# A change to a kernel

A Trainium2 kernel in raw Bass. Each change is traced through the code before it is run; then its result is given, and at the end why.

## The inputs

From the reference program:

~~~python
D_MODEL = 2048
BATCH = 1
SEQ = 256
DEPTH = 1
CHUNK = 64
HEAD_DIM = 128
D_MIX = D_MODEL
W_A = 6 * HEAD_DIM
W_B = 6 * HEAD_DIM
N_POOL_GROUPS = 4
POOL_WINDOWS = (2, 4, 8, 16)
G_C = HEAD_DIM
W_C = N_POOL_GROUPS * G_C
D_IN_TOT = 3 * W_A + 2 * W_B + W_C
K_SHORT = 3
K_CONFORMER = 31
K_FFN = 3
D_FF = 5632
RMS_EPS = 1e-6
LN_EPS = 1e-5
M_HEADS = 4
M_HEAD_DIM = 256
M_WIDTH = M_HEADS * M_HEAD_DIM
M_CHUNK = 128
CONV_WIDTH = 4
A_HEADS = 8
A_HEAD_DIM = 128
A_WIDTH = A_HEADS * A_HEAD_DIM
MOBA_BLOCK = 256
MOBA_TOPK = 3
Q_BLOCK = 128
ROPE_THETA = 10000.0
D_FF_2 = 4 * D_MODEL
NORM_EPS = 1e-6
SPLITS = (M_WIDTH, M_WIDTH, M_WIDTH, M_WIDTH, M_HEADS, M_HEADS,
          A_WIDTH, A_WIDTH, A_WIDTH, D_MODEL, D_MODEL)
IN_COLS = 4 * M_WIDTH + 2 * M_HEADS + 3 * A_WIDTH + 2 * D_MODEL
_drawn_inputs = setup_inputs
def setup_inputs(seed=0):
    out = dict(first_inputs(seed))
    for name, value in second_inputs(seed + 1).items():
        if name != "x":
            out[name + "_2"] = value
    return out
def setup_inputs(seed=0):
    import zlib
    import numpy as np
    out = dict(_drawn_inputs(seed))
    spreads = {}
    factors = {'conv_b_bias': 3.851,
     'ln_b_bias': 8.0,
     'conv_ffn_bias': 5.149,
     'conv_b_2': 8.0,
     'i_bias_2': 64.0}
    for name, (base, spread) in spreads.items():
        noise = np.random.default_rng([zlib.crc32(name.encode()), seed]).standard_normal(out[name].shape)
        drawn = base * np.exp(spread * noise) if base else spread * noise
        out[name] = __import__('jax').numpy.asarray(drawn.astype(out[name].dtype))
    for name, factor in factors.items():
        out[name] = (out[name] * factor).astype(out[name].dtype)
    return out
~~~

## The kernel

This version passes the check below. Parts that the changes do not touch are left out, as marked.

~~~python
def plan(shapes):
    off, at = {}, 0
    for name, n in shapes:
        off[name] = at
        at += n
    return off, at
PARAM_COLUMNS = [
    ("norm_mix_pre", 16), ("norm_mix_post", 16), ("norm_ffn_pre", 16), ("norm_ffn_post", 16),
    ("norm_mix_pre_2", 16), ("norm_mix_post_2", 16), ("norm_ffn_pre_2", 16), ("norm_ffn_post_2", 16),
    ("conv_a_w", 3 * 6), ("conv_b_w", 31 * 6), ("conv_b_bias", 6), ("ln_b_gain", 6), ("ln_b_bias", 6),
    ("pool_scale", 4), ("conv_ffn_w", 3 * 88), ("conv_ffn_bias", 88),
    ("conv_w_2", 4 * 16), ("conv_b_2", 16), ("mlstm_norm_2", 8), ("gate_bias", 2),
# ... lines 13 to 45 left out
def build(nc, xT, params, consts, positions, w_in, w_out, w_up, w_down,
# ... lines 47 to 53 left out
    T = 256
    D = 2048
    KT = D // 128
# ... lines 57 to 64 left out
    with ctx:
# ... lines 66 to 85 left out
        h_split = place("h_split", [128, KT, 2 * T], f32r)
# ... lines 87 to 92 left out
        squares = place("squares", [128, 2, 2, T])
        square_sum = place("square_sum", [128, 2, T])
        gate_pair = place("gate_pair", [128, 2, 2, T])
        root = place("root", [128, T])
        scale = place("scale", [128, T])
# ... lines 98 to 154 left out
        ps = ctx.enter_context(nc.psum_tensor("ps", [128, 8, 512], f32))
        def P(name, k=0, n=1):
            at = PARAM[name] + k
            return par[:, at:at + n] if isinstance(at, int) else par[:, bass.ds(at, n)]
        def K(name, k=0, n=1):
            return con[:, CONST[name] + k:CONST[name] + k + n]
        identity, ones = K("identity", 0, 128), K("ones", 0, 128)
        def bcast(row, tiles=2):
            return row.rearrange("p (a t) -> p a t", a=1).to_broadcast([128, tiles, T])
        def sem(name):
            return ctx.enter_context(nc.semaphore(name))
# ... lines 166 to 178 left out
            sem(n) for n in ("gains_loaded", "small_loaded", "pos_loaded", "forget_loaded", "stored"))
        cleared = sem("cleared")
# ... lines 181 to 186 stand in the diff
        floor_ready = sem("floor_ready")
        x_weighed = sem("x_weighed")
        x_settled = sem("x_settled")
# ... lines 190 to 192 left out
        root_ready = sem("root_ready")
        scale_ready = sem("scale_ready")
# ... lines 195 to 201 stand in the diff
        tanh_ready = sem("tanh_ready")
        glu_ready = sem("glu_ready")
# ... lines 204 to 251 left out
        m_gated = sem("m_gated")
# ... lines 253 to 271 left out
        (N_PRE1, N_LN, N_POST1, N_PREF1, N_POSTF1, N_PRE2, N_HEAD) = range(7)
        N_POST2, N_PREF2, N_POSTF2 = (N_HEAD + 4 + n for n in range(3))
        SUMMED = {e: n for n, e in enumerate(
            (N_PRE1, N_POST1, N_PREF1, N_POSTF1, N_PRE2, N_POST2, N_PREF2, N_POSTF2))}
        PRE = {e: n for n, e in enumerate((N_PRE1, N_PREF1, N_PRE2, N_PREF2))}
        POST = {e: n for n, e in enumerate((N_POST1, N_POSTF1, N_POST2, N_POSTF2))}
        NORM_BANK = {N_POSTF1: 0, N_POSTF2: 0, N_POST2: 5}
        FIRST_TWO = [(n % 2, n // 2) for n in range(8)]
        SUMMED_BEFORE = {e: max((f + 1 for f in (*SUMMED, N_LN) if f < e), default=0) for e in SUMMED}
# ... lines 281 to 298 stand in the diff
        def at_least(eng, s, value):
            if not isinstance(value, int) or value > 0:
                eng.wait_ge(s, value)
# ... lines 302 to 350 left out
        def ends_1(n, end):
            for c in range(17):
                o = n - last_of(lambda m: m, c)
                if 4 <= o <= 8:
# ... lines 355 to 361 stand in the diff
        def out_lasts(pieces):
            lasts = [pieces * (c + 1) - 1 for c in range(4)]
            if pieces == 6:
                lasts[0] = SHORT.index((0, 5))
            return lasts
        def out_ends(pieces, n):
            for c, last in enumerate(out_lasts(pieces)[:3]):
                if n - last in (4, 5):
                    return [(c, n - last - 4)]
            return []
# ... lines 372 to 374 left out
        CLOSING = {N_POST1: (4, 5, 6), N_POSTF1: (4, 5, 6), N_POST2: (6, 7, 3), N_POSTF2: (4, 5, 6)}
        def closing_tile(norm, t):
            bank, col = (CLOSING[norm][0], T * t) if t < 2 else (CLOSING[norm][t - 1], 0)
# ... lines 378 to 385 left out
        def tiles_of(bank):
            return ps[:, bank, :].rearrange("p (a t) -> p a t", a=2)
# ... lines 388 to 401 left out
        def _(sp):
# ... lines 403 to 458 left out
            sp.wait_ge(lo_ready, n.base * 2 + 2)
# ... lines 460 to 479 left out
            for g in range(4):
                with sp.Fori(1, 5) as i:
                    for b in range(4):
                        load(Step(M2 // 2 + 32 * g + b - 4, i, 4), w_up_2, 512 * b, i * 512 + (2048 * g - 512), 4)
# ... lines 484 to 494 stand in the diff
        def _(pe):
            def piece(n, p, kn, banks, rhs, pieces, need=None):
                (hi, lo), across = split_home(n), len(banks)
                pe.wait_ge(lo_ready, n.value(LO_CREDIT + 1))
                for kk in range(kn):
                    k = p * kn + kk
                    awaited = need(k) if need is not None else None
                    if awaited is not None:
# ... lines 503 to 518 left out
            def whole_piece(n, p, kn, banks, rhs, end, need=None):
                (hi, lo), across = split_home(n), 2 * len(banks)
                pe.wait_ge(lo_ready, n.value(LO_CREDIT + 1))
                for kk in range(kn):
                    k = p * kn + kk
                    awaited = need(k) if need is not None else None
# ... lines 525 to 584 left out
            def sum_norm(norm):
                pe.wait_ge(squares_added, ADDED_BEFORE[norm] + 8)
                sum_channels([square_sum[:, 0, :]], SUM_BANK[norm], stat_summed)
            def closing_chunk(norm, n, rhs, pieces, taken):
                for p in range(pieces - 1):
                    closing_piece(norm, n.plus(p), p, rhs, 2 * pieces - 1)
                total = ps[:, NORM_BANK.get(norm, 7), 0:T]
                pe.wait_ge(squares_added, ADDED_BEFORE[norm] + 6)
# ... lines 593 to 601 stand in the diff
                nc.tensor.matmul(total, ones, squares[:, 1, 1, :], start=False, stop=True).then_inc(stat_summed, 1)
            def gained(norm, pairs):
                return y_gained, 2 * GAINED * POST[norm] + 2 * pairs
# ... lines 605 to 613 left out
            def opened_by(norm):
                pe.wait_ge(opened, 2 * PRE[norm])
                pe.wait_ge(mean_ready, PRE[norm])
# ... lines 617 to 672 left out
            for g, n in enumerate(GROUPS1):
# ... lines 674 to 686 left out
                else:
                    with pe.Fori(0, 2) as i:
                        for c in range(2):
                            wide_chunk(Step(down1[g] + 2 * n * c, i, 4 * n), Step(qdown1[g] + 2 * c, i, 4), 4 * c,
                                       act_split, pieces=2 * n, need=need if c == 0 else None)
# ... lines 692 to 701 left out
            def mlstm(h, stage):
# ... lines 703 to 720 left out
                elif stage == 1:
                    pe.wait_ge(v_tok_ready, h + 1)
                    pe.wait_ge(s_ts_ready, h + 1)
                    for out, stationary in (((5, 0), lambda s: v_tok[:, s, 0:128]),
                                            ((5, T), lambda s: v_tok[:, s, 128:256]),
                                            ((6, 0), lambda s: ones)):
                        bank, col = out
# ... lines 728 to 781 left out
            def merge_chunks(i, between=lambda n: None):
                for c, first in enumerate(MERGE_FIRST):
                    pieces = 4 if c < 4 else 2
# ... lines 785 to 792 left out
            for c in range(3):
                if c == 2:
                    pe.wait_ge(*gained(N_POST2, 2))
# ... lines 796 to 798 left out
            pe.wait_ge(*gained(N_POST2, 4))
# ... lines 800 to 818 left out
            for c in range(3):
                wide_chunk(Step(M2 + 224 + 8 * c), Step(qM2 + 56 + 2 * c), 4 * (c % 2), act_split,
# ... lines 821 to 826 stand in the diff
                block_n = Step(n.base // 2, terms=tuple((i, r // 2) for i, r in n.terms))
# ... lines 828 to 839 left out
                nc.scalar.activation(split_home(n)[0], raw[:, slot, half:half + 1024], ACT.Copy).then_inc(hi_ready, 1)
            def low_copy(q, bank, last, tiles=2):
                act.wait_ge(piece_used, last.value(USED_CREDIT + 1))
                act.wait_ge(pair_combined, q.value(PAIR_CREDIT - 1))
                nc.scalar.activation(low[:, q.slot(2), 0:tiles, :], ps[:, bank:bank + tiles, T:2 * T],
                                     ACT.Copy).then_inc(low_ready, 1)
# ... lines 846 to 865 left out
            def take_root(norm, channels, times=1):
# ... lines 867 to 869 left out
                nc.scalar.activation(root[:, :], ps[:, NORM_BANK.get(norm, 7), 0:T], ACT.Sqrt, bias=eps,
                                     scale=times * times / channels).then_inc(root_ready, 1)
# ... lines 872 to 898 left out
            def chunk_end_1(c, o):
                kind, j = CHUNKS1[c]
                if o == 5 and kind == "gate":
                    act.wait_ge(first_combined, c + 1)
                    nc.scalar.activation(tanh_b[:, :, :], tanh_b[:, :, :], ACT.Tanh, scale=0.5).then_inc(tanh_ready, 1)
                elif o == 5 and kind == "v":
                    act.wait_ge(cv_ready, j + 1)
                    for t in range(2):
                        nc.scalar.activation(conv_a[:, t, :], cv[:, t, 2:2 + T], ACT.Copy,
                                             scale=P("conv_a_w", 12 + 2 * j + t)).then_inc(conv_a_started, 1)
                elif o == 7 and kind == "v":
                    act.wait_ge(a_mixed, j + 1)
                    nc.scalar.activation(act_split[:, 2 * j:2 * j + 2, 0:T], conv_a[:, :, :],
                                         ACT.Copy).then_inc(a_hi, 1)
            def layer_norm(n):
                def affine(j):
                    act.wait_ge(ln_scaled, j + 1)
                    for t in range(2 * j, 2 * j + 2):
                        nc.scalar.activation(conv_b[:, t, :], conv_b[:, t, :], ACT.Identity,
                                             scale=P("ln_b_gain", t), bias=P("ln_b_bias", t)).then_inc(ln_affine, 1)
                    act.wait_ge(ln_affine, 2 * j + 2)
                    nc.scalar.activation(ln_squares[:, 2 * j:2 * j + 2, :], conv_b[:, 2 * j:2 * j + 2, :], ACT.Tanh,
                                         scale=0.5).then_inc(ln_tanh, 1)
                def high(j):
                    act.wait_ge(ln_silu, j + 1)
                    nc.scalar.activation(act_split[:, 6 + 2 * j:8 + 2 * j, 0:T], conv_b[:, 2 * j:2 * j + 2, :],
                                         ACT.Copy, scale=0.5).then_inc(b_hi, 1)
                if n == SQUARE:
                    for j in range(3):
# ... lines 928 to 946 stand in the diff
                act.wait_ge(pool_summed, j + 1)
                for t in range(2):
                    k = 2 * j + t
                    nc.scalar.activation(act_split[:, 12 + k, 0:T], ps[:, 4 + j, T * t:T * t + T], ACT.Copy,
                                         scale=P("pool_scale", k)).then_inc(c_hi, 1)
# ... lines 952 to 967 left out
            def y_squares(norm, q, y):
                groups = len(GROUPS1) - 1 if norm == N_POSTF1 else len(GROUPS1) - 1 + 3
                square(norm, q, y_summed, 8 * (groups - 1) + q + 1, y[:, 2 * q:2 * q + 2, :])
                if q < GAINED:
                    act.wait_ge(squares_ready, 8 * SUMMED[norm] + q + 1)
                    gain_pair(norm, q, y, y[:, 2 * q:2 * q + 2, :])
            def gain_pair(norm, q, y, source):
                gain = {N_POST1: "norm_mix_post", N_POSTF1: "norm_ffn_post", N_POST2: "norm_mix_post_2",
                        N_POSTF2: "norm_ffn_post_2"}[norm]
                for t in range(2):
                    nc.scalar.activation(y[:, 2 * q + t, :], source[:, t, :], ACT.Copy, scale=P(gain, 2 * q + t)
                                         ).then_inc(y_gained, 1)
# ... lines 980 to 987 left out
            def last_mix(n0, norm, next_piece):
# ... lines 989 to 992 left out
                square_last(norm, ((half_summed, 2 * POST[norm] + 2), (piece_used, n0 + 31 + USED_CREDIT + 1)),
                            (closing_tile(norm, 2), closing_tile(norm, 3)))
            def out_product(n0, q0, pieces, norm, y, before):
                for n in range(4 * pieces):
                    split(Step(n0 + n))
# ... lines 998 to 1004 stand in the diff
                if next_piece is not None:
                    for p in range(5):
                        split(Step(next_piece + p))
                summed = 8 * (len(GROUPS1) - 2 + (3 if norm == N_POSTF2 else 0)) + 7
# ... lines 1009 to 1022 left out
            def start_conv(chunk, r, half, out):
                for t in range(2):
                    k = chunk.times(4).value(44 * half + 2 * r + t)
                    nc.scalar.activation(out[:, 2 * r + t, :], up_in[:, 2 * r + t, 2:2 + T], ACT.Identity,
                                         scale=P("conv_ffn_w", 2 * 88 + k), bias=P("conv_ffn_bias", k)
                                         ).then_inc(conv_started, 1)
            def gate_end(n0, q0, chunk, p):
# ... lines 1030 to 1036 left out
                if p in (6, 7):
                    r = p - 6
                    act.wait_ge(conv_done, chunk.times(2).value(r + 1))
                    pair = slice(2 * r, 2 * r + 2)
                    nc.scalar.activation(gate_tanh[:, pair, :], gate_conv[:, pair, :], ACT.Tanh,
                                         scale=0.5).then_inc(gate_ready, 1)
            def val_end(n0, q0, chunk, first, p):
# ... lines 1044 to 1050 left out
                if p in (6, 7):
# ... lines 1052 to 1054 left out
                    nc.scalar.activation(act_split[:, at2(k), 0:T], gate_conv[:, 2 * r:2 * r + 2, :], ACT.Copy,
                                         scale=0.5).then_inc(unit_hi, 1)
# ... lines 1057 to 1084 left out
            for g, n in enumerate(GROUPS1):
# ... lines 1086 to 1093 left out
                out_product(down1[g], qdown1[g], 2 * n, N_POSTF1 if last else None, y, before=lambda p: val_end(
                    Step(up1[g] + 16 * (n - 1)), Step(qup1[g] + 4 * (n - 1)), Step(first + n - 1), first, p))
                first += n
# ... lines 1097 to 1105 stand in the diff
                    nc.scalar.activation(row_g[0:4, :], row_g[0:4, :], ACT.Exp, scale=-1.0).then_inc(row_step, 1)
                    act.wait_ge(row_step, 2)
                    nc.scalar.activation(row_g[0:4, :], row_g[0:4, :], ACT.Ln, bias=ones[0:4, 0:1]
                                         ).then_inc(row_step, 1)
            def rope_tables():
                act.wait_ge(angle_ready, 1)
                nc.scalar.activation(sin[:, :], cos[:, :], ACT.Sin, scale=K("sign")).then_inc(table_step, 1)
# ... lines 1113 to 1117 left out
            def chunk_end_2(c, o):
# ... lines 1119 to 1122 left out
                elif o == 5 and kind in ("q", "k"):
# ... lines 1124 to 1130 left out
                    for t in range(2):
                        k = 8 * is_k + 2 * h + t
                        nc.scalar.activation(out[:, t, :], qk_in[:, t, 3:3 + T], ACT.Identity,
                                             scale=P("conv_w_2", 48 + k), bias=P("conv_b_2", k)
# ... lines 1135 to 1143 left out
            def mlstm(h, stage):
# ... lines 1145 to 1161 left out
                else:
                    act.wait_ge(m_gated, h + 1)
                    for t in range(2):
                        nc.scalar.activation(act_split[:, 2 * h + t, 0:T], h_m[:, t, :], ACT.Copy,
                                             scale=P("mlstm_norm_2", 2 * h + t)).then_inc(m_hi, 1)
            def attention(t, stage):
                if stage == 0:
# ... lines 1169 to 1171 left out
                    nc.scalar.activation(v_tok[:, t % 2, :], ps[:, 5, 0:T], ACT.Copy).then_inc(a_v_ready, 1)
# ... lines 1173 to 1178 left out
                elif stage == 2:
                    act.wait_ge(prob_turned, t + 1)
                    at_least(act, a_valued, t)
                    nc.scalar.activation(prob_t[:, :], ps[:, 6, 0:384], ACT.Copy).then_inc(prob_t_ready, 1)
                else:
                    act.wait_ge(a_valued, t + 1)
                    nc.scalar.activation(act_split[:, 8 + t, 0:T], ps[:, 7, 0:T], ACT.Copy).then_inc(a_hi_2, 1)
# ... lines 1186 to 1192 stand in the diff
                    if r in M_ACT:
                        mlstm(h, M_ACT.index(r))
# ... lines 1195 to 1199 left out
            for n in range(7, 4 * 28):
                if n > 7:
                    split(Step(piece2(n)))
                else:
                    act.wait_ge(forget_loaded, 16)
                    split(Step(G2))
# ... lines 1206 to 1212 stand in the diff
                q = turn.times(8).plus(qY2 + c)
                if o == 4:
                    low_copy(q, 2 * ((c + 1) % 2), turn.times(24).plus(Y2 + MERGE_LAST[c]))
                elif o == 5 and c < 4:
                    gate = (gate_pair, squares)[c // 2][:, c % 2, :, :]
                    combined(q)
                    nc.scalar.activation(gate, gate, ACT.Tanh, scale=0.5).then_inc(merge_tanh, 1)
                elif o == 5 and c % 2:
                    j = turn.times(2).plus(c // 2 - 2)
                    act.wait_ge(merge_summed, j.value(1))
                    nc.scalar.activation(merged[:, at2(j.times(2).value()), 0:T], scaled[:, 0, :, :],
                                         ACT.Copy, scale=0.5).then_inc(merge_hi, 1)
# ... lines 1225 to 1235 left out
            def relu_end(g, c, p):
                n, q = M2 + 64 * g + 8 * c, qM2 + 16 * g + 2 * c
                late = int(g == 0 and c == 0)
                if p - late in (4, 5):
                    r = p - late - 4
                    act.wait_ge(units_ready, 22 + 8 * g + 2 * c + r + 1)
                    nc.scalar.activation(act_split[:, 4 * c + 2 * r:4 * c + 2 * r + 2, 0:T],
                                         gate_conv[:, 2 * r:2 * r + 2, :], ACT.Copy).then_inc(unit_hi, 1)
                if p in (3, 4) and not late:
                    low_copy(Step(q + p - 3), 4 * (c % 2) + 2 * (p - 3), Step(n + 7))
            for g in range(4):
# ... lines 1247 to 1259 left out
                out_product(M2 + 64 * g + 32, qM2 + 16 * g + 8, 8, N_POSTF2 if g == 3 else None, y,
                            before=lambda p: relu_end(g, 3, p))
            last_chunk(N_POSTF2, y)
            act.wait_ge(squares_ready, 8 * SUMMED[N_POSTF2] + 8)
# ... lines 1264 to 1269 stand in the diff
            nc.gpsimd.memset(cv[:, :, 0:2], 0.0).then_inc(cleared, 1)
            nc.gpsimd.memset(pool_in[:, :, 0:16], 0.0).then_inc(cleared, 1)
            def sum_squares(norm):
                at_least(pool, stat_summed, SUMMED_BEFORE[norm])
                for q in range(1, 8 if norm in PRE else 6):
                    pool.wait_ge(squares_ready, 8 * SUMMED[norm] + q + 1)
                    if q > 1:
                        pool.wait_ge(squares_added, ADDED_BEFORE[norm] + q - 1)
                    nc.gpsimd.tensor_tensor(square_sum[:, :, :],
                                            square_sum[:, :, :] if q > 1 else squares[:, 0, :, :],
                                            squares[:, q % 2, :, :], ALU.add).then_inc(squares_added, 1)
                pool.wait_ge(squares_added, ADDED_BEFORE[norm] + (7 if norm in PRE else 5))
# ... lines 1282 to 1287 stand in the diff
                    pool.wait_ge(piece_used, USED_CREDIT + M1 + 2)
                    nc.gpsimd.memset(up_in[:, :, 0:2], 0.0).then_inc(cleared, 1)
# ... lines 1290 to 1305 stand in the diff
                def __init__(self):
# ... lines 1307 to 1319 left out
            def tt(out, a, b, op):
                return nc.vector.tensor_tensor(out, a, b, op)
            def stt(out, a, scalar, b, op0, op1):
                return nc.vector.scalar_tensor_tensor(out=out, in0=a, scalar=scalar, in1=b, op0=op0, op1=op1)
            def split(n):
# ... lines 1325 to 1328 left out
                tt(lo, raw[:, slot, half:half + 1024], hi.bitcast(f32), ALU.subtract).then_inc(lo_ready, 1)
# ... lines 1330 to 1342 left out
            def low_half(out, value, scale, high):
                return stt(out, value, scale, high.bitcast(f32), ALU.mult, ALU.subtract)
            def make_scale(norm, out=scale):
                dve.wait_ge(root_ready, norm + 1)
                nc.vector.reciprocal(out[:, :], root[:, :]).then_inc(scale_ready, 1)
                dve.wait_ge(scale_ready, ROOTS[norm] + 1)
            def make_floor(post):
                stt(pre_scale[:, :], root[:, :], 1e-6, root[:, :], ALU.mult, ALU.mult).then_inc(floor_ready, 1)
            def take_mean(norm):
                dve.wait_ge(floor_ready, PRE[norm])
                dve.wait_ge(stat_summed, norm + 1)
                stt(pre_scale[:, :], ps[:, SUM_BANK[norm], 0:T], 1 / D, pre_scale[:, :], ALU.mult, ALU.add).then_inc(mean_ready, 1)
            def add_squares(norm, *pairs):
                for q in pairs:
                    dve.wait_ge(squares_ready, 8 * SUMMED[norm] + q + 1)
# ... lines 1358 to 1365 left out
            def take_opened(norm, r, out):
                dve.wait_ge(piece_used, {N_PREF1: M1 + 7, N_PRE2: W2 + 6 + r, N_PREF2: M2 + 7}[norm] + USED_CREDIT + 1)
                tt(out, tiles_of(r), bcast(pre_scale[:, :]), ALU.mult).then_inc(opened, 1)
            def make_pre_scale(norm):
# ... lines 1370 to 1378 stand in the diff
                   ).then_inc(vector_step, steps.one())
            def weigh(k, tiles):
                tt(x[:, k:k + tiles, :], x[:, k:k + tiles, :], bcast(root[:, :], tiles), ALU.mult
                   ).then_inc(x_weighed, tiles)
            def add_y(post, y, gain, k, tiles):
                dve.wait_ge(x_weighed, 16 * POST[post] + k + tiles)
                if k < 2 * GAINED:
                    dve.wait_ge(y_gained, 2 * GAINED * POST[post] + k + tiles)
                    tt(x[:, k:k + tiles, :], x[:, k:k + tiles, :], y[:, k:k + tiles, :], ALU.add
                       ).then_inc(x_ready, tiles)
                else:
                    for t in range(k, k + tiles):
                        last = y[:, t, :]
                        if post in MIX_BANKS:
                            last = closing_tile(post, t - 12)
                        stt(x[:, t, :], last, P(gain, t), x[:, t, :], ALU.mult, ALU.add).then_inc(x_ready, 1)
            def finish_pair(q):
                dve.wait_ge(vector_step, steps.all(but=int(q < 7)))
# ... lines 1397 to 1406 stand in the diff
            for i in range(4):
                dve.wait_ge(x_loaded[i], 16)
                for q in (2 * i, 2 * i + 1):
                    pre_pair(N_PRE1, "norm_mix_pre", q)
# ... lines 1411 to 1487 left out
            def layer_norm(n):
                def pair(j):
# ... lines 1490 to 1494 left out
                def low_b(j):
                    dve.wait_ge(b_hi, j + 1)
                    low_half(act_split[:, 6 + 2 * j:8 + 2 * j, T:2 * T], pair(j), 0.5,
                             act_split[:, 6 + 2 * j:8 + 2 * j, 0:T]).then_inc(b_split, 1)
                if n == CENTER:
                    dve.wait_ge(mean_summed, 1)
                    for j in range(3):
                        stt(pair(j), bcast(ps[:, 6, 0:T]), -1 / 768, pair(j), ALU.mult, ALU.add).then_inc(centered, 1)
                elif n == VAR_FOLD:
# ... lines 1504 to 1508 left out
                    tt(square_sum[:, :, :], square_sum[:, :, :], ln_squares[:, 4:6, :], ALU.add).then_inc(ln_folded, 1)
                elif n == VAR_SCALE:
                    make_scale(N_LN)
# ... lines 1512 to 1524 stand in the diff
                dve.wait_ge(c_hi, 2 * j + 2)
                for t in range(2):
                    k = 2 * j + t
                    last = low_half(act_split[:, 12 + k, T:2 * T], ps[:, 4 + j, T * t:T * t + T], P("pool_scale", k),
# ... lines 1529 to 1552 left out
            def out_product(n0, q0, pieces, g, y, before, settled=None):
                for n in range(4 * pieces):
                    split(Step(n0 + n))
                    before(n)
                    for c, r in out_ends(pieces, n):
                        y_pair(g, Step(q0 + 2 * c + r), 4 * (c % 2) + 2 * r, y, 2 * c + r)
                    if settled is not None and n == 8:
# ... lines 1560 to 1565 stand in the diff
                        split(Step(next_piece + p))
                dve.wait_ge(half_summed, 2 * POST[post] + 1)
# ... lines 1568 to 1573 stand in the diff
                    split(Step(next_piece + 4))
            def post_and_pre(post, y, post_gain, pre, pre_gain, next_piece):
                at_least(dve, x_settled, 8 * POST[post])
                dve.wait_ge(root_ready, post + 1)
                for k in range(2):
# ... lines 1579 to 1587 stand in the diff
                make_floor(post)
            for n in range(32):
                split(Step(O1 + n))
# ... lines 1591 to 1596 stand in the diff
                    for t in range(2 * r, 2 * r + 2):
                        weight = P("conv_ffn_w", chunk.times(4).value(88 * k + 44 * half + t))
# ... lines 1599 to 1619 left out
            def val_end(q0, chunk, first, p):
# ... lines 1621 to 1623 left out
                if p in (5, 6):
# ... lines 1625 to 1627 left out
                    pair = slice(2 * r, 2 * r + 2)
# ... lines 1629 to 1706 left out
            def angles():
# ... lines 1708 to 1717 left out
                for part in TURN_PARTS:
                    dve.wait_ge(vector_step, steps.all())
                    stt(angle, turns, -part, angle, ALU.mult, ALU.add).then_inc(vector_step, steps.one())
# ... lines 1721 to 1727 left out
            def chunk_end_2(c, o):
                kind, h = CHUNKS2[c]
                q, bank = Step(pair2(c)), 2 * ((c + 1) % 2)
                is_k = int(kind in ("k", "ak"))
                if o == 4:
                    if kind in ("q", "k"):
                        at_least(dve, qk_convolved, 2 * h + is_k)
                        if c > 1:
                            combine(q, bank, qk_in[:, :, 3:3 + T], by=pre_scale)
                        else:
                            take_opened(N_PRE2, c, qk_in[:, :, 3:3 + T])
                    elif kind == "v":
                        at_least(dve, m_scored, h)
                        combine(q, bank, v_m[:, :, :], by=pre_scale)
                    elif kind == "o":
                        combine(q, bank, o_m[:, :, :], by=pre_scale)
                    else:
                        at_least(dve, a_scored, 2 * h)
                        combine(q, bank, {"aq": a_q, "ak": a_k, "av": a_v}[kind][:, :, :], by=pre_scale)
                elif o == 6 and kind in ("q", "k"):
# ... lines 1748 to 1817 left out
            def attention(t, stage):
# ... lines 1819 to 1843 left out
                else:
                    dve.wait_ge(a_hi_2, t + 1)
                    tt(act_split[:, 8 + t, T:2 * T], ps[:, 7, 0:T], act_split[:, 8 + t, 0:T].bitcast(f32),
# ... lines 1847 to 1857 stand in the diff
                    if r in M_DVE:
                        mlstm(h, M_DVE.index(r))
# ... lines 1860 to 1865 left out
            for n in range(7, 4 * 28):
                if n > 7:
                    split(Step(piece2(n)))
                else:
                    split(Step(G2))
                    add_squares(N_PRE2, 1, 2, 3)
                    split(Step(G2 + 1))
# ... lines 1873 to 1884 stand in the diff
                bank = 2 * ((c + 1) % 2)
                if c < 4:
                    if o == 4:
                        combine(q, bank, (gate_pair, squares)[c // 2][:, c % 2, :, :], by=pre_scale)
                    return
                half, branch = c // 2 - 2, c % 2
                if o == 4:
# ... lines 1892 to 1899 left out
                    if branch:
                        dve.wait_ge(vector_step, steps.all())
                        tt(scaled[:, 0, :, :], scaled[:, 0, :, :], out, ALU.add).then_inc(merge_summed, 1)
# ... lines 1903 to 1917 left out
            for n in range(32):
                split(Step(O2 + n))
# ... lines 1920 to 1925 stand in the diff
                if p - late in (4, 5):
# ... lines 1927 to 1955 left out
                out_product(M2 + 64 * g + 32, qM2 + 16 * g + 8, 8, g, y, settled=None if g else N_PREF2,
                            before=lambda p: relu_end(g, 3, p))
# ... lines 1958 to 1966 stand in the diff
                finish_pair(q)
# ... lines 1968 to 2020 left out
~~~

## The check

Each version is built for the chip and then run in the instruction-level simulator with its race detector on. The run must end, and the outputs must be finite and agree with the reference within bounds. A version can fail by a data race, a semaphore race, a deadlock, NaN or inf, wrong values, a read of memory that it has not written, or a refusal by the build. The simulator fills memory that was never written with NaN and refuses most reads of bytes that still belong to an earlier tile.

## Change 1, to the kernel above

~~~diff
--- before.py
+++ after.py
@@ -181,6 +181,7 @@
         squares_ready = sem("squares_ready")
         squares_added = sem("squares_added")
         half_summed = sem("half_summed")
+        pair_folded = sem("pair_folded")
         mean_ready = sem("mean_ready")
         table_loaded = sem("table_loaded")
         pre_scaled = sem("pre_scaled")
@@ -195,7 +196,8 @@
         x_ready = sem("x_ready")
         y_gained = sem("y_gained")
         y_scaled = sem("y_scaled")
-        pool_x_ready = sem("pool_x_ready")
+        sum_ready = sem("sum_ready")
+        sum_taken = sem("sum_taken")
         norm_hi = sem("norm_hi")
         h_ready = sem("h_ready")
         vector_step = sem("vector_step")
@@ -281,18 +283,18 @@
         ADDED_BEFORE = {e: sum(8 if f in PRE else 6 for f in SUMMED if f < e) for e in SUMMED}
         ROOTS = {e: n for n, e in enumerate(
             (N_PRE1, N_LN, N_POST1, N_POSTF1, *(N_HEAD + h for h in range(4)), N_POST2, N_POSTF2))}
-        M_PE, M_ACT, M_DVE = (0, 5, 10), (3, 4, 8, 10, 13, 15), (3, 5, 9, 14, 16)
+        M_PE, M_ACT, M_DVE = (4, 9, 14), (7, 8, 12, 14, 17, 19), (7, 9, 13, 18, 20)
         A_PE = ((2, 6, 9), (4, 9, 12))
         A_ACT, A_DVE = ((5, 6, 9, 12), (7, 8, 12, 15)), ((5, 7, 13), (7, 9, 16))
-        GATE_COLUMNS = 14
+        GATE_COLUMNS = 19
         BOUNDARY_SPLITS = {3: 5, 5: 6, 6: 7}
         SUM_BANK = {N_PRE1: 7, N_PREF1: 2, N_PRE2: 7, N_PREF2: 2}
         GAINED = 6
-        POOL_PAIRS = 3
+        SUMMED_PAIRS = {0: 7, 1: 1, 2: 2}
         TAPS_FROM, TAPS_OVER = 14, 61
         TAP_END = [TAPS_FROM + (31 * j + 30) * TAPS_OVER // 93 for j in range(3)]
-        MEAN_SUM, CENTER, SQUARE, VAR_SUM, VAR_FOLD, VAR_ROOT, VAR_SCALE = (
-            TAP_END[2] + d for d in (0, 2, 2, 2, 3, 3, 4))
+        MEAN_SUM, CENTER, SQUARE, VAR_SUM, VAR_FOLD, VAR_ROOT, VAR_SCALE, AFFINE, SILU = (
+            TAP_END[2] + d for d in (0, 3, 3, 2, 4, 5, 5, 6, 7))
         ROUND = 1.5 * 2.0 ** 23
         PI_BELOW = 3.1415925
         TURN_PARTS = turn_parts()
@@ -355,7 +357,7 @@
                     end(c, o)
         def ends_2(n, end):
             for c in range(28):
-                o = n - {0: 6, 1: 8}.get(c, 4 * c + 3)
+                o = n - {0: 7, 1: 8}.get(c, 4 * c + 3)
                 if 4 <= o <= 8:
                     end(c, o)
         SHORT = [(0, 0), (0, 1), (0, 2), (0, 3), (1, 0), (1, 1), (1, 2), (1, 3), (0, 4), (0, 5), (1, 4), (1, 5)]
@@ -484,11 +486,11 @@
                 with sp.Fori(1, 5) as i:
                     for b in range(4):
                         load(Step(M2 // 2 + 32 * g + 16 + b - 4, i, 4), w_down_2, 2048 * g + 512 * b, i * 512 - 512, 4)
-            for q in (3, 0, 4, 1, 5, 6, 2, 7):
-                if q < POOL_PAIRS:
-                    sp.wait_ge(pool_x_ready, q + 1)
+            for q in (0, 1, 3, 2, 4, 5, 6, 7):
+                if q in SUMMED_PAIRS:
+                    sp.wait_ge(sum_taken, q + 1)
                 else:
-                    sp.wait_ge(x_ready, 16 * POST[N_POSTF2] + q - POOL_PAIRS + 1)
+                    sp.wait_ge(x_ready, 16 * POST[N_POSTF2] + q - len(SUMMED_PAIRS) + 1)
                 sp.dma_start(outT[:, 2 * q:2 * q + 2, :], x[:, 2 * q:2 * q + 2, :]).then_inc(stored, 16)
             sp.wait_ge(stored, 8 * 16)
         @block.tensor
@@ -593,9 +595,8 @@
                 pe.wait_ge(*taken)
                 nc.tensor.matmul(total, ones, square_sum[:, 0, :], start=True, stop=False)
                 last_piece(norm, n.plus(pieces - 1), pieces - 1, rhs)
-                pe.wait_ge(squares_ready, 8 * SUMMED[norm] + 7)
-                for t in range(2):
-                    nc.tensor.matmul(total, ones, squares[:, 0, t, :], start=False, stop=False)
+                pe.wait_ge(pair_folded, POST[norm] + 1)
+                nc.tensor.matmul(total, ones, squares[:, 0, 0, :], start=False, stop=False)
                 pe.wait_ge(closing_squared, POST[norm] + 1)
                 nc.tensor.matmul(total, ones, squares[:, 1, 0, :], start=False, stop=False)
                 pe.wait_ge(squares_ready, 8 * SUMMED[norm] + 8)
@@ -821,6 +822,14 @@
                            need=units_2(3) if c == 0 else None)
             pe.wait_ge(pair_combined, PAIR_CREDIT + qM2 + 60)
             closing_chunk(N_POSTF2, Step(M2 + 248), act_split, 8, (pair_combined, PAIR_CREDIT + qM2 + 62))
+            pe.wait_ge(x_settled, 24)
+            for q, bank in SUMMED_PAIRS.items():
+                nc.tensor.matmul(ps[:, bank, :], identity, x[:, 2 * q:2 * q + 2, :].rearrange("p a t -> p (a t)"),
+                                 start=True, stop=False)
+            for q, bank in SUMMED_PAIRS.items():
+                pe.wait_ge(y_scaled, q + 1)
+                nc.tensor.matmul(ps[:, bank, :], identity, y[:, 2 * q:2 * q + 2, :].rearrange("p a t -> p (a t)"),
+                                 start=False, stop=True).then_inc(sum_ready, 1)
         @block.scalar
         def _(act):
             def split(n):
@@ -928,19 +937,20 @@
                         act.wait_ge(centered, j + 1)
                         nc.scalar.activation(ln_squares[:, 2 * j:2 * j + 2, :], conv_b[:, 2 * j:2 * j + 2, :],
                                              ACT.Square).then_inc(ln_squared, 1)
+                elif n == TAP_END[2] + 1:
                     at_least(act, scale_ready, ROOTS[N_LN])
                     nc.scalar.activation(root[:, 0:1], ones[:, 0:1], ACT.Sqrt).then_inc(table_loaded, 1)
                     act.wait_ge(table_loaded, 1)
                 elif n == VAR_ROOT:
                     take_root(N_LN, 768)
                     nc.scalar.activation(tanh_b[:, 0, 0:1], ones[:, 0:1], ACT.Tanh).then_inc(table_loaded, 1)
-                elif n == VAR_SCALE:
+                elif n == AFFINE:
                     affine(0)
                     affine(1)
-                elif n == VAR_SCALE + 1:
+                elif n == SILU:
                     affine(2)
                     high(0)
-                elif n == VAR_SCALE + 2:
+                elif n == SILU + 1:
                     high(1)
                     high(2)
             def pool_end(j):
@@ -998,7 +1008,8 @@
                     before(n)
                     for c, r in out_ends(pieces, n):
                         wide_end(Step(q0 + 2 * c), 4 * (c % 2), Step(n0 + out_lasts(pieces)[c]), r)
-                        if norm is not None:
+                    if norm is not None:
+                        for c, r in out_ends(pieces, n - 1):
                             y_squares(norm, 2 * c + r, y)
             def last_chunk(norm, y, next_piece=None):
                 load_table(norm)
@@ -1097,9 +1108,9 @@
             last_chunk(N_POSTF1, y, W2)
             post_and_pre(N_POSTF1, N_PRE2, "norm_mix_pre_2", W2)
             def gate_rows(n):
-                if n == 11:
+                if n == 13:
                     low_copy(Step(qG2), 4, Step(G2 + 1), tiles=1)
-                elif n == 12:
+                elif n == 15:
                     act.wait_ge(rows_split, 1)
                     nc.scalar.activation(row_g[0:4, :], row_f[0:4, :], ACT.Abs).then_inc(row_step, 1)
                     act.wait_ge(row_step, 1)
@@ -1186,7 +1197,7 @@
             def second_mixer(n):
                 ends_2(n, chunk_end_2)
                 gate_rows(n)
-                if n == 15:
+                if n == 45:
                     rope_tables()
                 for h in range(4):
                     r = n - 16 * (h + 1)
@@ -1206,7 +1217,7 @@
                     square_pre(N_PRE2, 6)
                     square_pre(N_PRE2, 7)
                     split(Step(G2 + 1))
-                if n == 9:
+                if n == 10:
                     take_pre_root(N_PRE2)
                 second_mixer(n)
             def merge_end(c, turn, o):
@@ -1264,6 +1275,9 @@
             gain_pair(N_POSTF2, 6, y, y[:, 12:14, :])
             take_root(N_POSTF2, D)
             gain_pair(N_POSTF2, 7, y, y[:, 14:16, :])
+            for q, bank in SUMMED_PAIRS.items():
+                act.wait_ge(sum_ready, q + 1)
+                nc.scalar.activation(x[:, 2 * q:2 * q + 2, :], tiles_of(bank), ACT.Copy).then_inc(sum_taken, 1)
         @block.gpsimd
         def _(pool):
             nc.gpsimd.memset(glu[:, :, 0:30], 0.0).then_inc(cleared, 1)
@@ -1282,6 +1296,8 @@
                 nc.gpsimd.tensor_tensor(square_sum[:, 0, :], square_sum[:, 0, :], square_sum[:, 1, :], ALU.add
                                         ).then_inc(squares_added, 1)
             for norm in SUMMED:
+                if norm == N_POST2:
+                    pool.wait_ge(x_settled, 16)
                 if norm == N_PRE1 or norm in POST:
                     sum_squares(norm)
                 if norm == N_POST1:
@@ -1290,16 +1306,6 @@
                 elif norm == N_PRE2:
                     pool.wait_ge(x_ready, 16 * (POST[N_POSTF1] + 1))
                     nc.gpsimd.memset(qk_in[:, :, 0:3], 0.0).then_inc(cleared, 1)
-            pool.wait_ge(scale_ready, ROOTS[N_POSTF2] + 1)
-            pool.wait_ge(x_settled, 24)
-            for q in range(POOL_PAIRS):
-                pair = slice(2 * q, 2 * q + 2)
-                pool.wait_ge(y_gained, 2 * GAINED * POST[N_POSTF2] + 2 * q + 2)
-                nc.gpsimd.tensor_tensor(y[:, pair, :], y[:, pair, :], bcast(scale[:, :]), ALU.mult
-                                        ).then_inc(y_scaled, 1)
-                pool.wait_ge(y_scaled, q + 1)
-                nc.gpsimd.tensor_tensor(x[:, pair, :], x[:, pair, :], y[:, pair, :], ALU.add
-                                        ).then_inc(pool_x_ready, 1)
         @block.vector
         def _(dve):
             class Taken:
@@ -1370,9 +1376,9 @@
                 dve.wait_ge(root_ready, norm + 1)
                 nc.vector.reciprocal(pre_scale[:, :], pre_scale[:, :]).then_inc(pre_scaled, 1)
                 dve.wait_ge(pre_scaled, PRE[norm])
-            def settle_pair(norm, q):
+            def settle_pair(norm, q, by=scale):
                 dve.wait_ge(squares_ready, 8 * SUMMED[norm] + q + 1)
-                tt(x[:, 2 * q:2 * q + 2, :], x[:, 2 * q:2 * q + 2, :], bcast(scale[:, :]), ALU.mult
+                tt(x[:, 2 * q:2 * q + 2, :], x[:, 2 * q:2 * q + 2, :], bcast(by[:, :]), ALU.mult
                    ).then_inc(x_settled, 1)
             def scale_pair(y, q):
                 tt(y[:, 2 * q:2 * q + 2, :], y[:, 2 * q:2 * q + 2, :], bcast(scale[:, :]), ALU.mult
@@ -1397,10 +1403,12 @@
                 dve.wait_ge(y_gained, 2 * GAINED * POST[N_POSTF2] + 2 * q + 2)
                 tt(x[:, 2 * q:2 * q + 2, :], x[:, 2 * q:2 * q + 2, :], y[:, 2 * q:2 * q + 2, :], ALU.add
                    ).then_inc(x_ready, 1)
+            def pre_tile(norm, gain, k):
+                dve.wait_ge(norm_hi, 16 * PRE[norm] + k + 1)
+                low_half(h_split[:, k, T:2 * T], x[:, k, :], P(gain, k), h_split[:, k, 0:T]).then_inc(h_ready, 1)
             def pre_pair(norm, gain, q):
                 for k in range(2 * q, 2 * q + 2):
-                    dve.wait_ge(norm_hi, 16 * PRE[norm] + k + 1)
-                    low_half(h_split[:, k, T:2 * T], x[:, k, :], P(gain, k), h_split[:, k, 0:T]).then_inc(h_ready, 1)
+                    pre_tile(norm, gain, k)
             dve.sem_inc(lo_ready, LO_CREDIT)
             dve.sem_inc(pair_combined, PAIR_CREDIT)
             dve.wait_ge(gains_loaded, 16)
@@ -1512,13 +1520,13 @@
                     for j in range(3):
                         dve.wait_ge(ln_squared, j + 1)
                         tt(pair(j), pair(j), bcast(scale[:, :]), ALU.mult).then_inc(ln_scaled, 1)
-                elif n == VAR_SCALE + 1:
+                elif n == SILU:
                     silu(0)
                     silu(1)
-                elif n == VAR_SCALE + 2:
+                elif n == SILU + 1:
+                    low_b(0)
                     silu(2)
-                    low_b(0)
-                elif n == VAR_SCALE + 3:
+                elif n == SILU + 2:
                     low_b(1)
                     low_b(2)
             def pool_end(j):
@@ -1560,6 +1568,9 @@
                         make_scale(settled - 1)
                     if settled is not None and 10 <= n < 26 and n % 2 == 0:
                         settle_pair(settled, (n - 10) // 2)
+            def fold_pair(post):
+                dve.wait_ge(squares_ready, 8 * SUMMED[post] + 7)
+                tt(squares[:, 0, 0, :], squares[:, 0, 0, :], squares[:, 0, 1, :], ALU.add).then_inc(pair_folded, 1)
             def last_chunk(post, y, end, next_piece=None):
                 if next_piece is not None:
                     for p in range(4):
@@ -1568,6 +1579,7 @@
                 tt(y[:, 12:14, :], tiles_of(CLOSING[post][0]), y[:, 12:14, :], ALU.add).then_inc(y_summed, 1)
                 dve.wait_ge(half_summed, 2 * POST[post] + 2)
                 tt(y[:, 14, :], closing_tile(post, 2), y[:, 14, :], ALU.add).then_inc(closing_added, 1)
+                fold_pair(post)
                 dve.wait_ge(piece_used, end + USED_CREDIT + 1)
                 tt(y[:, 15, :], closing_tile(post, 3), y[:, 15, :], ALU.add).then_inc(y_summed, 1)
                 if next_piece is not None:
@@ -1579,9 +1591,15 @@
                     weigh(k, 1)
                     add_y(post, y, post_gain, k, 1)
                 for q in range(8):
-                    pre_pair(pre, pre_gain, q)
+                    if q == 0:
+                        pre_tile(pre, pre_gain, 0)
                     if q < 7:
                         weigh(2 * q + 2, 2)
+                    if q == 0:
+                        pre_tile(pre, pre_gain, 1)
+                    else:
+                        pre_pair(pre, pre_gain, q)
+                    if q < 7:
                         add_y(post, y, post_gain, 2 * q + 2, 2)
                     if q in BOUNDARY_SPLITS:
                         split(Step(next_piece + BOUNDARY_SPLITS[q]))
@@ -1591,6 +1609,7 @@
                 first_mixer(O1 + n)
             for p in range(5):
                 split(Step(M1 + p))
+            fold_pair(N_POST1)
             post_and_pre(N_POST1, y, "norm_mix_post", N_PREF1, "norm_ffn_pre", M1)
             def taps_ffn(chunk, r, half, out, last_signal):
                 for k in (1, 0):
@@ -1847,11 +1866,11 @@
                        ALU.subtract).then_inc(a_split_2, 1)
             def second_mixer(n):
                 ends_2(n, chunk_end_2)
-                if n == 11:
+                if n == 13:
                     gate_rows()
-                elif n == 13:
+                elif n == 17:
                     gate_sums()
-                elif n == 14:
+                elif n == 44:
                     angles()
                 for h in range(4):
                     r = n - 16 * (h + 1)
@@ -1873,12 +1892,12 @@
                     add_squares(N_PRE2, 4, 5, 6, 7)
                 if n == 9:
                     take_mean(N_PRE2)
-                elif n == 10:
+                elif n == 11:
                     make_pre_scale(N_PRE2)
-                elif n == 12:
-                    make_scale(N_POSTF1)
-                elif 14 <= n < 30 and n % 2 == 0:
-                    settle_pair(N_PRE2, (n - 14) // 2)
+                elif n == 22:
+                    make_scale(N_POSTF1, square_sum[:, 1, :])
+                elif 32 <= n < 80 and n % 6 == 2:
+                    settle_pair(N_PRE2, (n - 32) // 6, square_sum[:, 1, :])
                 second_mixer(n)
             def merge_end(c, turn, o):
                 q = turn.times(8).plus(qY2 + c)
@@ -1920,6 +1939,7 @@
                 merge_ends(24 + n, lambda c, o: merge_end(c, Step(3), o))
             for p in range(5):
                 split(Step(M2 + p))
+            fold_pair(N_POST2)
             post_and_pre(N_POST2, y_2, "norm_mix_post_2", N_PREF2, "norm_ffn_pre_2", M2)
             def relu_end(g, c, p):
                 late = int(g == 0 and c == 0)
@@ -1958,9 +1978,13 @@
             last_chunk(N_POSTF2, y, M2 + 255)
             dve.wait_ge(x_settled, 24)
             make_scale(N_POSTF2)
-            dve.wait_ge(y_gained, 2 * GAINED * POST[N_POSTF2] + 2 * POOL_PAIRS + 2)
-            scale_pair(y, POOL_PAIRS)
-            for q in range(POOL_PAIRS, 8):
+            for q in SUMMED_PAIRS:
+                dve.wait_ge(y_gained, 2 * GAINED * POST[N_POSTF2] + 2 * q + 2)
+                tt(y[:, 2 * q:2 * q + 2, :], y[:, 2 * q:2 * q + 2, :], bcast(scale[:, :]), ALU.mult
+                   ).then_inc(y_scaled, 1)
+            dve.wait_ge(y_gained, 2 * GAINED * POST[N_POSTF2] + 2 * len(SUMMED_PAIRS) + 2)
+            scale_pair(y, len(SUMMED_PAIRS))
+            for q in range(len(SUMMED_PAIRS), 8):
                 if q < 7:
                     dve.wait_ge(y_gained, 2 * GAINED * POST[N_POSTF2] + 2 * q + 4)
                     scale_pair(y, q + 1)
~~~

### Trace

1. The hunks in order.
- New semaphores `pair_folded`, `sum_ready`, `sum_taken`; `pool_x_ready` goes.
- mLSTM stages move by +4 (`M_PE`, `M_ACT`, `M_DVE`), `GATE_COLUMNS` 14 to 19, `SUMMED_PAIRS = {0: 7, 1: 1, 2: 2}`, and layer-norm steps are respread with `AFFINE`, `SILU`.
- `ends_2`: chunk 0's base goes from 6 to 7; chunk 1 stays at 8.
- SP stores: new order and waits.
- PE: `closing_chunk` reads one folded tile; identity matmuls of x and y go into banks 7, 1, 2.
- ACT: layer-norm steps, `y_squares` one step later, gate rows at 13 and 15, rope at 45, `take_pre_root` at 10, three copies from PSUM into x.
- Pool: `x_settled` wait before `N_POST2`; the final x/y loop removed.
- DVE: `settle_pair` with `by`, `pre_tile`, SILU order, `fold_pair`, gate rows 13 and 17, angles 44, pre-scale 11, `make_scale(N_POSTF1, square_sum[:, 1, :])` at 22, settles from 32, final `y_scaled` products.

2. Final sums. The waits on `pool_x_ready` go with its increments. DVE increments `y_scaled` three times, once per pair; PE waits `q + 1`. The x matmuls open each bank with `start=True`, the y matmuls close it with `sum_ready`. ACT waits `sum_ready` at `q + 1`, copies to x, increments `sum_taken`; SP waits that for 0, 1, 2. Each output is 512 fp32, one whole bank, which the Trainium skill's PSUM page allows. Closing tiles sit in banks 4, 5, 6 and the statistic in bank 0. `(pair_combined, PAIR_CREDIT + qM2 + 62)` covers chunk 2's pairs 60 and 61, so banks 1 and 2 are free; bank 7's earlier pair is covered by the wait for `qM2 + 60`. The x operands are settled under `pe.wait_ge(x_settled, 24)`, three norms of eight. The sums close.

3. SP order: the remaining pairs wait `16 * POST + q - 3 + 1`. DVE loops q = 3..7, so pair 3 gives count 1 and pair 7 count 5. It closes.

4. `fold_pair`: does DVE block ACT? In `last_chunk` DVE has already incremented `y_summed` for tiles 12 and 13 and `closing_added`, so ACT's square of pair 6 has that input before the fold waits `8 * SUMMED + 7`. Pool sums a POST norm only to q = 5, so it does not read pair 6. PE waits `pair_folded` at `POST + 1`; the folds come in order POST1, POSTF1, POST2, POSTF2. The printed waits show no cycle here.

5. `y_squares` delayed by one: for 8 pieces the last chunk-2 ends are n = 27, 28, now 28, 29, below 32. For 6 pieces `lasts` is 9, 11, 17; ends 21, 22 become 22, 23, below 24. All pairs still run.

6. Layer norm: `TAP_END[2]` = 14 + 5612 // 93 = 74. DVE centres at 77, ACT squares at 77, DVE folds at 78, ACT takes the root at 79, DVE scales at 79, ACT affine at 80, SILU at 81. At 81 `high(0)` waits `silu(0)` on DVE 81, which needs `ln_tanh` from ACT 80. At 82 DVE does `low_b(0)` (`b_hi` from ACT 81), then `silu(2)`; ACT `high(2)` waits that. At 83 `low_b(1)`, `low_b(2)`. No cycle among ACT and DVE. Whether PE's first use of `act_split[:, 6:12]` tolerates the later step rests on left-out lines.

7. Deferred scale: reciprocal of `root` at n = 22 goes to `square_sum[:, 1, :]`. Head 0's first DVE stage is at 16 + 7 = 23, so the `scale_ready` order POSTF1 (3) then head 0 (4) stands. Settles occur at 32, 38, ..., 74, eight pairs, and Pool waits `x_settled` 16 before it rewrites `square_sum`. Any other uses of `square_sum` inside the heads would stand in left-out lines.

8. mLSTM shift: head h's next-to-last DVE stage is at 16h + 34, while the next head's o chunk is combined into `o_m` at 16h + 35. The gap is one step, still in order on DVE. The last stage is 64 + 20 = 84, below 112. Attention's base is left out.

9. `ends_2`, by hand. For c = 0, o = n - 7, so o = 4, 5, 6 at n = 11, 12, 13. For c = 1, o = n - 8, so o = 4 at n = 12. `make_pre_scale(N_PRE2)` is at n = 11 ahead of `second_mixer`, so chunk 0's `take_opened` has its scale.

10. Does chunk 1 still find `qk_in` free at n = 12? At o = 4 a q or k chunk runs `at_least(dve, qk_convolved, 2 * h + is_k)` and then `take_opened(N_PRE2, c, qk_in[:, :, 3:3 + T])`. In DVE's `chunk_end_2` the `c > 1` test stands only in this branch and `opened_by` elsewhere counts `2 * PRE[norm]` openings, so chunks 0 and 1 are both of the q/k kind. With chunk 0 as q of head 0, chunk 1 waits for at least 1: chunk 0's convolution has to be over, as `qk_in` is one buffer.

11. When is chunk 0's convolution over? `CONV_WIDTH = 4`. ACT starts it at o = 5 with the one tap `P("conv_w_2", 48 + k)`, reading `qk_in[:, t, 3:3 + T]`. The other three taps belong to DVE's branch `elif o == 6 and kind in ("q", "k")`. For chunk 0 that is n = 13. Pool's printed work has no taps.

12. In the earlier version chunk 0's o = 6 fell at n = 12, and `for c in range(28)` calls `end(0, 6)` before `end(1, 4)` in the same step: the taps precede the wait on the DVE queue. After the change, step 12 calls `end(0, 5)`, for which DVE's printed branches do nothing, then `end(1, 4)`. DVE waits for `qk_convolved` >= 1, while chunk 0's taps come at step 13, behind that wait on the same in-order engine.

13. Could the increment come from elsewhere? Its line is left out. A count that says `qk_in` is read out has to follow the three taps, all of which stand later on DVE. If it came instead after ACT's first tap, DVE would overwrite `qk_in` ahead of its own taps, giving wrong values; the passing pair of bases 6 and 8, exactly two apart, fits the first reading.

14. Consequences: DVE stops at n = 12, no further `lo_ready` is raised, and PE stops in `pe.wait_ge(lo_ready, ...)`. ACT then stalls for want of used pieces and SP waits on `stored`. The later n = 15 overlap (chunk 2, a v or other chunk) is never reached.

15. Ranking: the wait of step 12 is met on every schedule, since it is a program-order cycle inside one queue. The open places (layer-norm lateness, attention's base, rope's buffers) are only possibilities. The forecast is a hang in the second mixer's first chunks, with wrong values the lesser alternative if the count is raised before the taps.

Verdict before the run: it deadlocks (chance of passing: 6 in 100).

### Result

The version deadlocked.

~~~text
DeadlockException: Deadlock detected!
simulate(): machine quiescent with 7 timeline(s) still parked — deadlock:
  Core 0: DVE waits for an instruction of its own.
  The program has branches, so an instruction said to be still to come may never run.
  Core 0: DVE is stuck at I-19920 (EventSemaphore, just before kernel.py:1327): qk_convolved (Sem186) is 0 and must be >= 1. DVE I-19935 (TensorScalarPtr, kernel.py:1329) would add 1, but comes 8 instructions after this wait, on the same engine; 7 more instructions would add to it.
  Core 0: ACT is stuck at I-15341 (Activation, kernel.py:1144): opened (Sem110) is 3 and must be >= 4. DVE I-19921 (TensorTensor, kernel.py:1327) would add 1, but comes 1 instruction after I-19920, where DVE is stuck; 2 more instructions would add to it.
  Core 0: SP is stuck at I-567 (DMACopy, kernel.py:412): lo_ready (Sem105) is 387 and must be >= 388. DVE I-19923 (TensorTensor, kernel.py:1327) would add 1, but comes 2 instructions after I-19920, where DVE is stuck; 434 more instructions would add to it.
  Core 0: PE is stuck at I-6564 (EventSemaphore, just before kernel.py:514): pair_combined (Sem108) is 68 and must be >= 69. DVE I-19939 (TensorTensor, kernel.py:1327) would add 1, but comes 10 instructions after I-19920, where DVE is stuck; 102 more instructions would add to it.
  Core 0: PL is stuck at I-17366 (EventSemaphore, just before kernel.py:1292): x_settled (Sem136) is 8 and must be >= 16. DVE I-20083 (TensorTensor, kernel.py:1327) would add 1, but comes 87 instructions after I-19920, where DVE is stuck; 15 more instructions would add to it.
~~~

## Trying a fix

Steps 10 to 12 found it: I-19920 is chunk 1's wait for `qk_convolved` >= 1, and I-19935, eight instructions later on DVE, is its increment. Base 9 restores the two-step gap; putting chunk 0 back at 6 would precede `make_pre_scale` at 11.

~~~diff
--- before.py
+++ after.py
@@ -358,5 +358,5 @@
         def ends_2(n, end):
             for c in range(28):
-                o = n - {0: 7, 1: 8}.get(c, 4 * c + 3)
+                o = n - {0: 7, 1: 9}.get(c, 4 * c + 3)
                 if 4 <= o <= 8:
                     end(c, o)
~~~

At n = 13 chunk 0's taps now precede chunk 1's wait on DVE, and at n = 15 chunk 1's taps precede chunk 2's combine. Banks 0 and 1 are released one step later for chunk 1, still likely before more splits are needed. The later mLSTM stages, attention's left-out base and the final PSUM sums were never reached, so one of them may hide a second fault. Passing is more likely than not. Chance of passing: 73 in 100.

The patched version failed with a data race.

~~~text
RaceCondition: Single-core race (core 0)
WRITE(o_m_87) without proper synchronization with prior op READ(o_m_87) which is DVE instruction #1222, but this WRITE is only synchronized with DVE instructions through #1221.
Prior Instruction I-20095 : DVE TensorScalarPtr wait:S[vector_step]>=471 out=[dt.float32@h_m_92_set:[[512, 128], [1, 512]]] in=[dt.float32@o_m_87_set:[[512, 128], [1, 512]], 1, dt.float32@h_m_92_set:[[512, 128], [1, 512]]] op0=AluOpType.add reverse0=False op1=AluOpType.mult reverse1=False apply_transpose=False is_tensor_scalar_addr=False is_scalar_tensor_tensor=True is_tensor_tensor_scan=False negate_second_output=False  update:S[m_gated]++1
[cut]
~~~

### A second try, on top of the first

The first fault is gone; one that it hid now shows. I-20095, DVE's instruction #1222, reads `o_m` and adds 1 to `m_gated`; a later write to `o_m` is synchronized only through #1221. The rest of the message is cut. ACT's last stage, at r = 19, waits `m_gated`, so the read likely lies in `M_DVE`'s stage r = 18, n = 16h + 34. The next head's o chunk is likely chunk 4h + 7, combined at 16h + 35. With r = 14 in the older table, the last DVE stage at 16h + 32 likely waited for ACT's copy and so covered the read; the change moved it to 16h + 36. The o branch needs its own wait, as the q, k and v branches have. Waiting for `m_gated` >= h there keeps the shifted stages; other printed buffers of this branch are already guarded.

~~~diff
--- before.py
+++ after.py
@@ -1760,4 +1760,5 @@
                         combine(q, bank, v_m[:, :, :], by=pre_scale)
                     elif kind == "o":
+                        at_least(dve, m_gated, h)
                         combine(q, bank, o_m[:, :, :], by=pre_scale)
                     else:
~~~

I-20095 carries the increment, so the wait orders the overwrite after that read. ACT's `m_gated` wait at h + 1 suggests one count per head, and the count comes one step earlier on DVE, so no cycle should arise. Other left-out stages that lost a covering wait through the shift, attention, and the unreached PSUM sums of x and y remain as risks. Passing is somewhat more likely than not. Chance of passing: 66 in 100.

The patched version passed the check.

The run confirms both lines together: the deadlock and the race are gone. Nothing was run on a chip. The patch cures both faults. It gives up a step of chunk 1's lead over chunk 2, and DVE now waits for `m_gated` before it overwrites `o_m`. "Banks 0 and 1 are released one step later" is false: only bank 1 is. The stages named for the race are guesses at left-out lines.

## Why change 1 failed

An increment queued behind its own wait on an in-order engine cannot arrive; this comes from the code and the message. In the passing kernel both events fell at n = 12, and `for c in range(28)` calls `end(0, 6)` before `end(1, 4)`. The patch puts both at n = 13 in that same order. The Trainium skill's PSUM page calls the VectorE queue strict FIFO, so a chip would hang too (not run).

The race has another rule: in the check, queue order on DVE does not by itself show that an earlier read has completed before a later write. Before the change the wait of a later stage likely supplied that for `o_m`; the added wait on `m_gated` supplies it directly. Whether a chip would go wrong at `o_m` without that wait is not shown: both accesses are on DVE's one queue, and only the check has reported them.

The trace in hindsight. The forecast was right. Steps 9 to 12 decided it.

Step 14 is false on the stall points of the other engines. "PE stops in `pe.wait_ge(lo_ready, ...)`": PE stands at `pair_combined`. "ACT then stalls for want of used pieces": ACT stands at `opened`. "SP waits on `stored`": SP stands at `lo_ready`.

Step 13 rested on a left-out line. The message settles it: the increment is on DVE, after the wait.

Step 8 saw the one-step gap before `o_m` is combined and took "still in order on DVE" as enough. The first try's run shows that it was not: with the deadlock gone, the check reports a race there. The doubts on `act_split` timing (step 6), `square_sum` inside the heads (step 7) and attention's base (step 8) rested on left-out lines too. The patched version leaves those places as they are, so they do not fail this check.

To carry over. When a software-pipelined schedule shifts one chunk but not its neighbour, recompute for each single-buffer semaphore the step of its wait and of its increment. If both are on one in-order engine, the increment must be issued first, call order within a shared step included. Then list each buffer whose last read moved closer to its next write, and find the wait or explicit drain that covers that read: for the check, DVE's queue order alone is not one.
